# A change to a kernel

A Trainium2 kernel in raw Bass. Each change is traced through the code before it is run; then its result is given, and at the end why.

## The inputs

From the reference program:

~~~python
D_MODEL = 1024
BATCH = 1
SEQ = 256
DEPTH = 2
N_EVEN = (DEPTH + 1) // 2
N_ODD = DEPTH // 2
EPS = 1e-6
GDN_HEADS = D_MODEL // 256
GDN_DK = 128
GDN_DV = 128
GDN_CONV = 4
GDN_CHUNK = 64
SB_HEADS = D_MODEL // 128
SB_DH = 64
SB_BLOCK = 128
RET_HEADS = D_MODEL // 256
RET_DK = 256
RET_DV = 512
RET_CHUNK = 128
ROPE_BASE = 10000.0
FFN_HIDDEN = ((8 * D_MODEL // 3 + 255) // 256) * 256
GDN_QK = GDN_HEADS * GDN_DK
GDN_VW = GDN_HEADS * GDN_DV
SB_W = SB_HEADS * SB_DH
HYB_SPLITS = (GDN_QK, GDN_QK, GDN_VW, GDN_VW, GDN_HEADS, GDN_HEADS, SB_W, SB_W, SB_W)
HYB_IN = sum(HYB_SPLITS)
CONV_CH = 2 * GDN_QK + GDN_VW
MIX_W = GDN_VW + SB_W
RET_QK = RET_HEADS * RET_DK
RET_VW = RET_HEADS * RET_DV
RET_SPLITS = (RET_QK, RET_QK, RET_VW, RET_VW)
RET_IN = sum(RET_SPLITS)
MIX_WIDTH = D_MODEL
LRU_WIDTH = MIX_WIDTH // 2
LRU_BLOCKS = 8
LRU_BLOCK_DIM = LRU_WIDTH // LRU_BLOCKS
CONV_WIDTH = 4
LRU_C = 8.0
N_HEADS = 8
HEAD_DIM = (MIX_WIDTH - LRU_WIDTH) // N_HEADS
def setup_inputs(seed=0):
    out = dict(first_inputs(seed))
    for name, value in second_inputs(seed + 1).items():
        if name != "x":
            out[name + "_2"] = value
    return out
def setup_inputs(seed=0):
    import zlib
    import numpy as np
    out = dict(_drawn_inputs(seed))
    spreads = {}
    factors = {'sb_q_norm': 4.908,
     'sb_k_norm': 5.047,
     'lru_ba_2': 24.877,
     'lru_bx_2': 8.0,
     'cmp_pos_k_2': 33.556,
     'cmpk_b1_2': 50.342,
     'cmpk_b2_2': 64.0,
     'cmp_pos_v_2': 4.536,
     'cmpv_b1_2': 6.725,
     'cmpv_b2_2': 4.46,
     'gn_lru_g_2': 5.456,
     'gn_nsa_g_2': 5.116}
    for name, (base, spread) in spreads.items():
        noise = np.random.default_rng([zlib.crc32(name.encode()), seed]).standard_normal(out[name].shape)
        drawn = base * np.exp(spread * noise) if base else spread * noise
        out[name] = __import__('jax').numpy.asarray(drawn.astype(out[name].dtype))
    for name, factor in factors.items():
        out[name] = (out[name] * factor).astype(out[name].dtype)
    return out
~~~

## The kernel

This version passes the check below. Parts that the changes do not touch are left out, as marked.

~~~python
from contextlib import ExitStack
import numpy as np
import concourse.bass as bass
from concourse import mybir
F32 = mybir.dt.float32
F32R = mybir.dt.float32r
U32 = mybir.dt.uint32
ALU = mybir.AluOpType
AF = mybir.ActivationFunctionType
AX = mybir.AxisListType
P = 128
T = 256
# ... lines 13 to 35 left out
N_CST = _place(CST, [
    ("ident", 128), ("ones", 128), ("iota", 128), ("tri", 128),
# ... lines 38 to 53 left out
    def up(self, name=None):
        self.value += 1
        if name is not None:
            self.mark(name)
        return self.handle, 1
# ... lines 59 to 72 left out
    def then_inc(self, *a):
        return self
# ... lines 75 to 132 left out
def bc(v, shape):
    return v.to_broadcast(list(shape))
def quarter(i):
    return slice(i * 128, (i + 1) * 128)
def heads4(v):
    return v.rearrange("p (h t) -> p h t", h=4)
def program(nc, dr, out):
# ... lines 140 to 165 left out
    keepm, keepr = place("keep", 1024), place("keep_r", 1024, F32R, o_keep)
    o_oh = at[0]
    ohm, ohr0 = place("oh", 1024), place("oh_r0", 1024, F32R, o_oh)
# ... lines 169 to 175 left out
    ident, ones, iota, tri = (cst0[:, quarter(i)] for i in range(4))
    cact, epsc = small_v[:, 132:140], small_v[:, 140:141]
    gmat = gmem.rearrange("p (t e) -> p t e", t=T)
    def bank(i, k=1):
        return PS[:, i, :] if k == 1 else PS[:, i:i + k, :]
# ... lines 181 to 218 left out
    for l in range(2):
        units += [(dr["w_in2c"][l, i], UNIT) for i in MIX_COLS[0:8]]
        units += [(dr["w_in2a"][l][i][:, 0:280 * n], 280 * n) for i, n in enumerate((3, 3, 2))]
# ... lines 222 to 239 left out
    place_of = {j: k for k, j in enumerate(halved)}
# ... lines 241 to 264 left out
    Q = Trio("route", sem)
    Z = Trio("spread", sem)
    trios = [W, X, N, C, G, K, A, R, S, L, Q, Z]
# ... lines 268 to 291 left out
    ada_acc = {m: keepm[:, 512 * i:512 * i + 512] for i, m in enumerate(ADDED)}
# ... lines 293 to 295 left out
    M.back(m1)
    sk_qT, sk_kT = M.get(1024, (4, 256)), M.get(1024, (4, 256))
    sk_aT = M.get(3072, (8, 384))
    sk_ta, sk_sp = (v.rearrange("p a n -> p (a n)")[:, 0:768].rearrange("p (h t) -> p h t", h=2) for v in sqkv[0:2])
    gfour = [M.get(512, (4, 128)) for _ in range(23)]
    gsq = gfour[0:4]
    ktok, vb, vnew = gfour[4:6], gfour[6:8], gfour[8:10]
    ET, LT, AT = gfour[0:2], gfour[10:12], gfour[12:14]
    NT, Dm, DT = gfour[14:16], gfour[16:18], gfour[18:20]
    qd, wT, S1 = gfour[20], gfour[21], gfour[22]
    kbe, kdec = gfour[2], gfour[3]
    Xm = ET
    gb = M.get(8 * 9)
    g_, beta, gcs, gtot, eg, ekd, be = (gb[:, 8 * i:8 * i + 8] for i in range(7))
    g3, beta3, gc3, ekd3, be3 = (v.rearrange("p (a h) -> p a h", a=2) for v in (g_, beta, gcs, ekd, be))
    nf0 = ohm
    hy_tmp = gmem[:, 0:2048].rearrange("p (a n) -> p a n", a=2)
    M = Room(gmem, [(2 * FM * 256, 32768 - 10240)])
    ff_aux = M.get(NAUX * UNIT, (NAUX, UNIT))
    ff_b, ff_acc = M.get(1024, (2, 512)), M.get(1024, (2, 512))
    ff_h = M.get(2048, (2, 1024))
    sg = M.get(1024, (2, 2, 256))
    M = Room(gmem, [(0, 32768 - 10240)])
    rvqk = M.get(8192)
    rv = rvqk[:, 0:4096].rearrange("p (a n) -> p a n", a=2)
    rqk = [rvqk[:, 4096 + 2048 * i:6144 + 2048 * i].rearrange("p (k t) -> p k t", k=8) for i in range(2)]
    re_aux = M.get(NAUX * UNIT, (NAUX, UNIT))
    re_b, re_acc = M.get(1024, (2, 512)), M.get(1024, (2, 512))
    rcon = M.get(1536)
    cos, sin = rcon[:, 0:256], rcon[:, 256:512]
    dec = rcon[:, 512:1536].rearrange("p (h t) -> p h t", h=4)
    rgw = M.get(4096)
    rg = rgw.rearrange("p (a n) -> p a n", a=2)
    re_h = rgw[:, 0:2048].rearrange("p (a n) -> p a n", a=2)
    rest = M.get(2048)
    rtmp = [rest[:, 0:256], rest[:, 256:512]]
    rob = [v[:, 512 * i:512 * i + 512] for v in (keepm, ohm, crf, rcon) for i in range(2)]
    rAT = rest[:, 512:2048].rearrange("p (h t) -> p h t", h=4)
    re_tmp = rest.rearrange("p (a n) -> p a n", a=2)
    aux_of = [ff_aux, re_aux]
    FFN_BANKS = (0, 4, 6)
    bias_of, acc_of = [ff_b, re_b], [ff_acc, re_acc]
    M = Room(gmem, [(0, 32768)])
    M.get(3200)
    btok, b2v = M.get(280), M.get(128)
    al = [alr[:, 0:1024].rearrange("p (h s) -> p h s", h=8), alr[:, 1024:3072].rearrange("p (h s) -> p h s", h=8)]
    ident_r = alr[:, 3072:3200]
    ccon = M.get(246)
    cmpb = ccon[:, 0:240].rearrange("p (a h c) -> p a h c", a=2, h=8)
    cmpv, rmask = ccon[:, 240:242], ccon[:, 242:246]
    wab = M.get(1024, (8, 128))
    w1, w2 = M.get(4096, (32, 128)), M.get(256, (2, 128))
    nqT, kv = M.get(1024, (4, 256)), M.get(1024, (4, 256))
    vtok = M.get(560, (2, 280))
    lcb = M.get(4 * 259, (4, 259))
    gl, xc = M.get(1024, (4, 256)), M.get(1024, (4, 256))
    ra, ri, av = M.get(1024, (4, 256)), M.get(1024, (4, 256)), M.get(1024, (4, 256))
    a2 = lcb.rearrange("p m t -> p (m t)")[:, 0:1024].rearrange("p (m t) -> p m t", m=4)
    kin = M.get(1920, (2, 32, 30))
    hk = M.get(30)[0:64].rearrange("p (g c) -> p g c", g=2)
    hvm = M.get(256)
    hv4 = hvm[64:128].rearrange("p (g r c) -> p g r c", g=2, r=4)
    kcT, vct = M.get(30, (2, 15)), M.get(128)
    vcb = M.get(512, (2, 4, 64))
    onsa = M.get(1024, (2, 512))
    cscm = M.get(512)
    csc = cscm.rearrange("p (a h c) -> p a h c", a=2, h=8)
    pcT = M.get(512, (4, 128))
    cmx = M.get(48, (3, 2, 8))
    nmx, smx, ivx = M.get(32, (2, 2, 8)), M.get(32, (2, 2, 8)), M.get(32, (2, 2, 8))
    gates = M.get(48, (2, 24))
    gate3 = gates.rearrange("p a (h b) -> p a h b", b=3)
    ering, tring = [M.get(512) for _ in range(4)], [M.get(512) for _ in range(4)]
    nscr = M.get(512)
    assert M.spans[0][0] <= 32768 - 2048
    my = gmem[:, 32768 - 2048:32768].rearrange("p (a n) -> p a n", a=2)
    l1g, l1b = crf, ohm
    M = Room(gmem, [(16384, 32768)])
    skT, i16 = M.get(256, (2, 128)), M.get(16)
    pqT = gmem[:, 0:4096].rearrange("p (i t) -> p i t", i=16)
    sc2 = [M.get(2048, (16, 128)) for _ in range(2)]
    keep = keepm.rearrange("p (j t) -> p j t", j=4)
    gate_hi = keepr[:, 512:768]
    sv, si, sif = M.get(256, (16, 16)), M.get(256, (16, 16)), M.get(256, (16, 16))
    cand = M.get(640, (8, 80))
    cv, ci = M.get(128, (8, 16)), M.get(256)
    slot = M.get(384, (3, 128))
    big = M.get(2048, (128, 16))
    rsm = M.get(16)
    siu = si.bitcast(U32)
    cu3 = ci[:, 0:128].bitcast(U32).rearrange("p (h k) -> p h k", h=8)
    oh = [v.rearrange("p (j s n) -> p j s n", j=4, s=2) for v in (ohr0, ohr1)]
    oha = cr.rearrange("p (i j n) -> p i j n", i=2, j=4)
    ohaf = crf.rearrange("p (i j n) -> p i j n", i=2, j=4)
    gel = [xmem[:, i * 256:(i + 1) * 256] for i in range(8)]
    NGEL = 4
    def spills(l, e):
        return spilled[e % 8], 16 * ((16 if e % 8 < 4 else 15) * l + e // 8 + 1)
    def reloads(l, q):
        return back_in[q % 8], 16 * ((15 * l + q // 8) if q % 8 < 4 else (16 * l + q // 8 + 1))
    xo = xrf[:, 0:2048].rearrange("p (a n) -> p a n", a=2)
    l2g, l2b = xrf[:, 2048:3072], ohm
    ccr = cr.rearrange("p (i s t) -> p i s t", i=2, s=2)
    gabs = cr[:, 0:128].rearrange("p (s k n) -> p s k n", s=2, k=KD)
    def head(hh):
        return slice(64 * (hh // 4), 64 * (hh // 4) + 64), hh % 4
    lam8, lamt, qb8 = small_v[:, 76:84], small_v[:, 84:116], small_v[:, 116:124]
    rn, rt = small_v[:, 124:128], small_v[:, 128:132]
    BANKS = [(br, a, h0, 4 - 2 * a) for br, a in ((0, 1), (1, 1), (0, 0), (1, 0)) for h0 in range(0, 8, 4 - 2 * a)]
    def bank_of(st):
        br, a, h0, nh = BANKS[st]
        return br, a, h0, nh, 128 * (a + 1), st + 1 == len(BANKS) or BANKS[st + 1][0:2] != (br, a)
    pick, rest = [1.5, 1.0] * 8, [1.4] + [1.8, 1.0] * 4 + [0.8] + [1.2] * 12 + [0.7, 0.9, 2.0, 0.5]
    spread_ = [1.7, 0.75] * 34
    both = [v for i in range(68) for v in spread_[i:i + 1] + (pick + rest)[i:i + 1]]
    costs = pick[-4:] + rest + both + spread_
    PACE, done_ = [], 0
    for e in range(NEXP):
        n = 0
        while done_ + n < len(costs) and sum(costs[:done_ + n]) < sum(costs) * (e + 1) / (NEXP - 4):
            n += 1
        PACE.append(n)
        done_ += n
    def order(s):
        bg = Weave()
        s["prologue"]()
        s["first_sums"]()
        for i, (m, q) in enumerate(FIRST):
            s["modulate"](m, q)
            if i == 11:
                s["first_norm"](0)
        s["first_norm"](1)
        for p in range(6):
            for i in range(2):
                s["qkv"](p, i)
                bg.run(3)
            if p % 2:
                bg.add(s["conv"](p // 2))
        for i in range(4):
            s["gate_rows"](i)
            bg.run(3)
            if i in (1, 2):
                s["gab_rows"](i - 1)
        bg.finish()
        bg.add(s["gdn"]())
        for i, (m, q) in enumerate(SECOND):
            if i > 1:
                bg.run(3)
            s["modulate"](m, q)
        stick = s["stick"]()
        for c in range(3):
            for i in range(4):
                s["stick_rows"](c, i)
                bg.run(3)
            if c == 0:
                s["stick_q"]()
            if c == 1:
                bg.add(stick)
        for i, (m, q) in enumerate(THIRD):
            s["modulate"](m, q)
            if i % 2:
                bg.run(6)
            if i == 11:
                s["add_up"](ADDED[0])
        bg.until_done(stick)
# ... lines 461 to 610 left out
    def tensor_program(pe):
# ... lines 612 to 617 left out
        def mm(o, pairs, first=True, final=True, skip=False):
            for i, (a, b) in enumerate(pairs):
# ... lines 620 to 649 left out
        def row_unit(banks, src, i, of, n, kn, ku):
            j, hi, lo = next_unit()
            hi, lo = (v.rearrange("p (k n) -> p k n", k=kn) for v in (hi, lo))
            for a in range(2):
                ta = quarter(a)
# ... lines 655 to 658 left out
        def out_unit(b, src, k, k0, of):
            j, hi, lo = next_unit()
            for a in range(2):
                for n in range(2):
                    e = slice(512 * n, 512 * n + 512)
                    ins = mm3(bank(b + 2 * a + n), [(src[:, 0, k, quarter(a)], src[:, 1, k, quarter(a)],
                                                     hi[:, e], lo[:, e])], k == k0, k == of - 1, True)
            ins.then_inc(*W.pe.up(j))
        def out_last(b, c_of, ks, sig):
            pair = {}
            for a in range(2):
                for k in ks:
# ... lines 671 to 673 left out
                    for n in range(2):
                        e = slice(512 * n, 512 * n + 512)
                        ch, cl = c_of(k)
                        ins = mm3(bank(b + 2 * a + n), [(ch[:, quarter(a)], cl[:, quarter(a)], hi[:, e], lo[:, e])],
# ... lines 678 to 680 left out
                    elif k == ks[1]:
                        ins.then_inc(*X.pe.up(("half", sig)))
        def rows_of(src):
            return lambda k: (src[:, 0, k, :], src[:, 1, k, :])
        def turn4(b, src, t0, sig):
            for j in range(4):
                ins = pe.transpose(bank(b)[:, quarter(j)], src[:, t0 + 128 * j:t0 + 128 * j + 128], ident)
# ... lines 688 to 692 left out
        def modulate(m, q):
# ... lines 694 to 701 left out
            mm(bank(b), [(bc(cact[:, 2 * q + k:2 * q + k + 1], [P, P]), raws[j % NRAW][:, k * 512:(k + 1) * 512])
# ... lines 703 to 753 left out
        def gab_rows(step):
# ... lines 755 to 759 left out
            else:
                pe.wait_ge(*X.dve["gabT"])
                for a in range(2):
                    ins = pe.transpose(bank(2)[:, 8 * a:8 * a + 8], gabT[:, quarter(a)], ident[0:8, 0:8])
# ... lines 764 to 771 left out
        def gdn():
# ... lines 773 to 786 left out
            for a in range(2):
                for c, src in enumerate((k_, v_)):
# ... lines 789 to 791 left out
                    for hh in range(4):
                        ins = pe.transpose(bank(b)[:, quarter(hh)], src[:, hh, quarter(a)], ident)
# ... lines 794 to 796 left out
            for a in range(2):
                claim(7)
                for hh in range(4):
                    i = a * 4 + hh
                    ins = mm(bank(7)[:, quarter(hh)], [(bc(g_[:, i:i + 1], [P, P]), tri)])
# ... lines 802 to 805 left out
                for hh in range(4):
                    ins = mm(bank(4)[:, quarter(hh)], [(k_[:, hh, quarter(a)], k_[:, hh, quarter(a)])])
# ... lines 808 to 810 left out
                for hh in range(4):
                    i = a * 4 + hh
                    ins = mm(bank(5)[:, quarter(hh)], [(bc(beta[:, i:i + 1], [P, P]), ident)])
# ... lines 814 to 817 left out
                for hh in range(4):
                    ins = mm(bank(6)[:, quarter(hh)], [(k_[:, hh, quarter(a)], q_[:, hh, quarter(a)])])
# ... lines 820 to 823 left out
            for a in range(2):
                claim(4 + a)
                pe.wait_ge(*G.dve["DT", a, 6])
                for hh in range(4):
                    ins = mm(bank(4 + a)[:, quarter(hh)], [(DT[a][:, hh, :], vb[a][:, hh, :])])
# ... lines 829 to 832 left out
            for hh in range(4):
                ins = mm(bank(6)[:, quarter(hh)], [(kbe[:, hh, :], DT[1][:, hh, :])])
# ... lines 835 to 839 left out
            for hh in range(4):
                ins = mm(bank(7)[:, quarter(hh)], [(kdec[:, hh, :], vnew[0][:, hh, :])])
# ... lines 842 to 846 left out
            for hh in range(4):
                ins = mm(bank(4)[:, quarter(hh)], [(wT[:, hh, :], S1[:, hh, :])])
# ... lines 849 to 851 left out
            for a in range(2):
# ... lines 853 to 855 left out
                for hh in range(4):
# ... lines 857 to 859 left out
                    ins = mm(bank(5 + a)[:, quarter(hh)], pairs)
# ... lines 861 to 865 left out
        def levels(a):
            b1, b2 = 4 + 2 * a, 5 + 2 * a
            for lv in range(7):
# ... lines 869 to 873 left out
                for hh in range(4):
                    ins = mm(bank(b1)[:, quarter(hh)], [(NT[a][:, hh, :], ident if lv == 0 else Dm[a][:, hh, :])])
# ... lines 876 to 885 left out
                if lv < 6:
                    for hh in range(4):
                        mm(bank(b1)[:, quarter(hh)], [(DT[a][:, hh, :], Xm[a][:, hh, :])])
                    drained[b1] = G.dve["Dm", a, lv]
                for hh in range(4):
                    ins = mm(bank(b2)[:, quarter(hh)], [(Xm[a][:, hh, :], DT[a][:, hh, :])])
# ... lines 892 to 895 left out
        def stick():
            sq, sk, sv_ = sqkv
            yield
            for c, src in enumerate((sq, sk)):
# ... lines 900 to 931 left out
            for a in range(2):
                claim(2 + a)
                for hh in range(8):
                    e = slice(64 * hh, 64 * hh + 64)
                    pairs = [(sk_aT[:, hh, quarter(a)], sv_[:, 0, e])]
# ... lines 937 to 1013 left out
        def ret_products():
            pe.wait_ge(*R.dve["AT", 3])
            pe.wait_ge(*X.act["rv", 3, 1])
            for hh in range(4):
                for a in range(2):
# ... lines 1019 to 1021 left out
                    pairs = [(rAT[:, hh, quarter(a)], rv[:, 0, e])]
# ... lines 1023 to 1110 left out
        def cmp_scores(l):
# ... lines 1112 to 1115 left out
            for a in range(2):
                for m in range(4):
                    ins = mm(s8[:, a, m, :], [(nqT[:, m, quarter(a)], kcT.rearrange("p g c -> p (g c)"))])
            ins.then_inc(*S.pe.up(("s", l)))
            drained[6] = S.dve["s", l]
        def cmp_turn(l):
            claim(6)
            pe.wait_ge(*S.dve["p", l])
            for j in range(4):
                ins = pe.transpose(bank(6)[:, quarter(j)],
# ... lines 1126 to 1139 left out
        def att_scores(l, st):
# ... lines 1141 to 1146 left out
            for i in range(nh):
                pr, m = head(h0 + i)
                ins = mm(o[:, i, :], [(nqT[pr, m, quarter(a)], kv[pr, 1 + br, 0:w_])], False, i == nh - 1, True)
# ... lines 1150 to 1153 left out
        def att_turn(l, st):
# ... lines 1155 to 1157 left out
            for j in range(4):
                ins = pe.transpose(bank(b)[:, quarter(j)], ering[st % 4][:, quarter(j)], ident)
            ins.then_inc(*S.pe.up(("t", l, st)))
            drained[b] = (S.dve, S.act)[st % 2]["t", l, st]
        def att_values(l, st):
# ... lines 1163 to 1166 left out
            for i in range(nh):
                hh, v0 = h0 + i, 128 * br + 64 * ((h0 + i) // 4)
                ins = mm(bank(7)[:, 64 * hh:64 * hh + 64],
                         [(tring[st % 4][:, quarter(i * (a + 1) + s_)], vtok[:, s_, v0:v0 + 64]) for s_ in range(a + 1)])
# ... lines 1171 to 1180 left out
        def lru_norm(l):
            claim(5)
            pe.wait_ge(*L.act["sq", l])
            for a in range(2):
                ins = mm(bank(5)[:, a:a + 1], [(ra[:, m, quarter(a)], ones[:, 0:1]) for m in range(4)])
# ... lines 1186 to 1196 left out
        def first_half(l, a, units_):
            for k, j, hi, lo in units_:
                for n in range(2):
                    e = slice(512 * n, 512 * n + 512)
                    ins = mm3(bank(2 + 2 * a + n), [(xr[:, 0, k, quarter(a)], xr[:, 1, k, quarter(a)], hi[:, e], lo[:, e])],
# ... lines 1202 to 1238 left out
        def scan(l):
            pe.wait_ge(sub_in[l], 32)
            for p in range(8):
# ... lines 1242 to 1244 left out
                for a in range(2):
                    for c in range(2):
                        ins = mm(bank(b)[:, quarter(2 * a + c)], [(pqT[:, 2 * p + c, quarter(a)], skT[:, c, :])])
# ... lines 1248 to 1252 left out
        def router(l, a):
# ... lines 1254 to 1257 left out
            for j in range(3):
                ins = pe.transpose(bank(3)[:, quarter(j)], slot[:, j, :], ident)
            ins.then_inc(*Q.pe.up(("slot", l, a)))
            drained[3] = Q.dve["keep", l, a]
            yield
        def spread(l, a):
            pe.wait_ge(*Q.dve["keep", l, a])
            for i in range(34):
                yield
                if 0 < i < 33:
                    g = (i - 1) % 2
                    claim(4 + 2 * g, 5 + 2 * g)
                    pe.wait_ge(*Z.dve["oh", l, a, i - 1])
                    pe.wait_ge(*Z.act["oh", l, a, i - 1])
                    for j in range(4):
                        ins = mm(bank(4 + 2 * g + j // 2)[:, 256 * (j % 2):256 * (j % 2) + 256],
                                 [(oha[:, g, j, :], oh[g][:, j].rearrange("p s n -> p (s n)"))])
                    ins.then_inc(*Z.pe.up((l, a, i - 1)))
                    drained[4 + 2 * g] = drained[5 + 2 * g] = Z.dve["g", l, a, i - 1]
# ... lines 1277 to 1283 left out
        def peer_v(l, e):
# ... lines 1285 to 1292 left out
            for a in range(2):
                for n in range(2):
                    v = slice(n * 512, (n + 1) * 512)
                    ins = mm3(bank(2 * a + n), [(ccr[:, c, 0, quarter(a)], ccr[:, c, 1, quarter(a)], hi[:, v], lo[:, v])],
# ... lines 1297 to 1315 left out
    def scalar_program(act):
# ... lines 1317 to 1352 left out
        def hi_of(tag, dst, a, g, b):
            act.wait_ge(*N.pe[tag, "t", a, g])
            f(dst[:, 0, 4 * g:4 * g + 4, quarter(a)], bank(b).rearrange("p (k t) -> p k t", k=4),
# ... lines 1356 to 1491 left out
        def stick():
# ... lines 1493 to 1499 left out
            for c, dst in enumerate((sk_qT, sk_kT)):
# ... lines 1501 to 1554 left out
        def ffn_gate(l, m):
            s_ = sg[:, m % 2, 0, :]
            act.wait_ge(*X.dve["sum", l, m])
            f(s_, s_, AF.Silu).then_inc(*X.act.up(("silu", l, m)))
# ... lines 1559 to 1637 left out
        def cmp_hidden(l):
            act.wait_ge(*S.pe["h", l])
            for i in range(2):
# ... lines 1641 to 1644 left out
                else:
                    act.wait_ge(*zeroed[l, "hv"])
                    f(hv4[:, :, :, 0:15], bc(h.unsqueeze(2), [64, 2, 4, 15]), AF.Gelu_apprx_tanh,
# ... lines 1648 to 1656 left out
        def lru_decay(l):
            for j, (dst, bias) in enumerate(((ra, "ba"), (ri, "bx"))):
# ... lines 1659 to 1764 left out
        def spread(l, a):
            act.wait_ge(*Q.dve["keep", l, a])
            for i in range(34):
                if i < 32:
                    g = i % 2
                    if i > 1:
                        act.wait_ge(*Z.pe[l, a, i - 2])
                    elif a:
                        act.wait_ge(*Z.pe[l, 0, 30 + i])
                    for j in range(4):
                        tk = 128 * a + 4 * i + j
                        f(ohaf[:, g, j, :], iota, AF.Square, bias=keep[:, 1, tk:tk + 1]).then_inc(*Z.act.up())
                    act.wait_ge(*Z.act.now)
                    f(oha[:, g, :, :], ohaf[:, g, :, :], AF.Relu, scale=-1.0,
                      bias=1.0).then_inc(*Z.act.up(("oh", l, a, i)))
                if i > 1:
                    g, t4 = 4 + 2 * (i % 2), 128 * a + 4 * (i - 2)
                    act.wait_ge(*Z.pe[l, a, i - 2])
                    f(gmat[:, t4:t4 + 4, :].rearrange("p (b j) e -> p b j e", b=2),
                      bank(g, 2).rearrange("p b (j s e) -> p b j s e", j=2, s=2)[:, :, :, 1, :],
                      AF.Copy).then_inc(*Z.act.up(("g", l, a, i - 2)))
# ... lines 1786 to 1834 left out
    def vector_program(dve):
        ahead = Ahead()
        def ts(o, a, s1, s2, op0, op1=None):
            if op1 is None:
                return dve.tensor_scalar(o, a, s1, None, op0)
            return dve.tensor_scalar(o, a, s1, s2, op0, op1)
        def tt(o, a, b, op):
            return dve.tensor_tensor(o, a, b, op)
        def stt(o, a, s, b, op0, op1):
            return dve.scalar_tensor_tensor(out=o, in0=a, scalar=s, in1=b, op0=op0, op1=op1)
        def own(T_):
            dve.wait_ge(*T_.dve.now)
        def split(step=1):
            for j in ahead.to_split(step):
# ... lines 1849 to 1857 left out
                for a_, b_, c_ in first:
                    stt(lo[:, a_:b_], raws[j % NRAW][:, a_:b_], c_, hi[:, a_:b_].bitcast(F32), ALU.mult, ALU.subtract)
                if c is None:
                    tt(lo[:, a:b], raws[j % NRAW][:, a:b], hi[:, a:b].bitcast(F32), ALU.subtract).then_inc(*W.dve.up(j))
                else:
                    stt(lo[:, a:b], raws[j % NRAW][:, a:b], c, hi[:, a:b].bitcast(F32), ALU.mult,
# ... lines 1864 to 1866 left out
        def zero(v, shape=None):
            o = ones[:, 0:1]
            for _ in range(len(shape or ()) - 2):
                o = o.unsqueeze(2)
            return ts(v, bc(o, shape or [v.shape[0], v.shape[1]]), 0.0, None, ALU.mult)
        def root(T_, name, v, scale, eps):
            own(T_)
            ts(v, v, scale, eps, ALU.mult, ALU.add).then_inc(*T_.dve.up((name, "var")))
            dve.wait_ge(*T_.act[name, "root"])
            dve.reciprocal(v, v).then_inc(*T_.dve.up((name, "rstd")))
        def inverse_root(T_, name, v, scale, eps):
            own(T_)
            ts(v, v, scale, eps, ALU.mult, ALU.add).then_inc(*T_.dve.up((name, "var")))
            dve.wait_ge(*T_.act[name, "root"])
        def newton(T_, name, y, v, t):
# ... lines 1882 to 1884 left out
            ts(y.bitcast(U32), t.bitcast(U32), -1.0, float(0x5f3759df), ALU.mult, ALU.add).then_inc(*T_.dve.up())
            for i in range(3):
# ... lines 1887 to 1889 left out
                stt(t, t, -0.5, v, ALU.mult, ALU.mult).then_inc(*T_.dve.up())
                own(T_)
                stt(y, t, 1.5, y, ALU.add, ALU.mult).then_inc(*T_.dve.up(name if i == 2 else None))
        def softplus(T_, name, v, tmp):
# ... lines 1894 to 1896 left out
            stt(a, v, -1.0, v, ALU.mult, ALU.max).then_inc(*T_.dve.up((name, "abs")))
            dve.wait_ge(*T_.act[name, "exp"])
            ts(w, a, 1.0, None, ALU.add).then_inc(*T_.dve.up((name, "w")))
            dve.wait_ge(*T_.act[name, "ln"])
            ts(w, w, -1.0, None, ALU.add).then_inc(*T_.dve.up())
            own(T_)
            ts(m, w, 0.0, None, ALU.is_equal).then_inc(*T_.dve.up())
# ... lines 1904 to 1914 left out
            stt(v, v, 0.0, q, ALU.max, ALU.add).then_inc(*T_.dve.up((name, "sp")))
        def lo_of(tag, dst, a, g, b):
            d = dst[:, :, 4 * g:4 * g + 4, quarter(a)]
# ... lines 1918 to 1920 left out
        def prologue():
            dve.wait_ge(start_in, 16)
            dve.wait_ge(col_in, 16)
            ts(epsc, ones[:, 0:1], EPS, None, ALU.mult).then_inc(*G.dve.up("epsc"))
# ... lines 1925 to 1927 left out
            for l in range(2):
                ts(lam8[:, 4 * l:4 * l + 4], col(f"lam{l}", 0, 4), -1.0, None, ALU.mult).then_inc(*L.dve.up())
                ts(qb8[:, 4 * l:4 * l + 4], col(f"bin{l}", 8, 4), 0.125, None, ALU.mult).then_inc(*L.dve.up())
            softplus(L, "lam", lam8, lamt)
            own(L)
            ts(lam8, lam8, -8.0, None, ALU.mult).then_inc(*L.dve.up("lam"))
        def first_sums():
            v, t, y = (small_v[:, i:i + 2] for i in (2, 4, 0))
            dve.wait_ge(*N.act["hyb", "sq", 1])
            ts(v, v, 1.0 / D, EPS, ALU.mult, ALU.add).then_inc(*N.dve.up())
            newton(N, ("hyb", "rstd"), y, v, t)
        def modulate(m, q):
# ... lines 1940 to 1943 left out
            if m in ADDED:
# ... lines 1945 to 1947 left out
                for k in range(2):
                    r, c = raws[j % NRAW][:, k * 512:(k + 1) * 512], cact[:, 2 * q + k:2 * q + k + 1]
                    if q + k == 0:
                        ts(acc, r, c, None, ALU.mult).then_inc(*X.dve.up())
                    else:
                        own(X)
                        stt(acc, r, c, acc, ALU.mult, ALU.add).then_inc(*X.dve.up(("used", j) if k else None))
                if q == 3:
                    X.dve.mark(("acc", m))
            elif q == 3:
# ... lines 1958 to 1964 left out
                if m in (2, 3):
                    own(X)
                    stt(d, d, 1.0, hy_nm[:, 512 * (m - 2):512 * (m - 2) + 512], ALU.add,
# ... lines 1968 to 1971 left out
                    for a in range(2):
                        stt(hy_h[:, a, e], x[:, a, e], small_v[:, a:a + 1], hy_aa[:, e], ALU.mult,
# ... lines 1974 to 1986 left out
        def stick_q():
            tmp = sk_aT.rearrange("p h t -> p (h t)")[:, 0:1024]
            dve.wait_ge(hyb_in, 112)
            stt(sbq, sbq, 0.125, sbk, ALU.mult, ALU.mult).then_inc(*K.dve.up())
# ... lines 1991 to 1996 left out
        def ada_norm(tag):
# ... lines 1998 to 2009 left out
            for a in range(2):
                v = ss[:, a:a + 1]
                dve.wait_ge(*N.act[tag, "sq", a])
                ts(v, v, 1.0 / D, EPS, ALU.mult, ALU.add).then_inc(*N.dve.up((tag, "var", a)))
# ... lines 2014 to 2017 left out
                for g in range(2):
                    e = slice(512 * g, 512 * g + 512)
                    stt(h[:, a, e], h[:, a, e], v, sh[:, e], ALU.mult, ALU.add).then_inc(*N.dve.up((tag, "h", a, g)))
# ... lines 2021 to 2030 left out
        def conv(c):
            dve.wait_ge(*X.act["qkv", 2 * c + 1])
            own(C)
            for m in range(4):
                d = qkv[c][:, m, :]
                for j in range(4):
                    wc = col("hconv", j * 12 + c * 4 + m)
                    s = hy_cb[c][:, m, j:j + 256]
                    if j == 0:
                        ts(d, s, wc, None, ALU.mult).then_inc(*C.dve.up())
                    else:
                        own(C)
                        stt(d, s, wc, d, ALU.mult, ALU.add).then_inc(*C.dve.up(("cv", c) if m == j == 3 else None))
# ... lines 2044 to 2061 left out
        def gdn():
# ... lines 2063 to 2065 left out
            tt(g3, gab[:, :, 0:4], bc(dtb.unsqueeze(1), [P, 2, 4]), ALU.add).then_inc(*G.dve.up())
            dve.wait_ge(*X.act["gate", 1])
            for a in range(2):
                g4 = gate[:, a, :].rearrange("p (h e) -> p h e", h=4)
                tt(g4, g4, bc(gdnn.unsqueeze(1), [P, 4, 128]), ALU.mult).then_inc(*G.dve.up("gate" if a else None))
# ... lines 2071 to 2075 left out
            stt(g3, g3, -1.0, bc(nea.unsqueeze(1), [P, 2, 4]), ALU.mult, ALU.mult).then_inc(*G.dve.up("g"))
            for i in range(4):
# ... lines 2078 to 2081 left out
                stt(v, v, f, tmp, ALU.mult, ALU.mult).then_inc(*G.dve.up("unit qk" if i == 3 else None))
# ... lines 2083 to 2091 left out
            for a in range(2):
                yield
                dve.wait_ge(*G.pe["tok", a, 1])
                tt(vb[a], heads4(bank(6)), bc(beta3[:, a, :].unsqueeze(2), [P, 4, 128]),
# ... lines 2096 to 2099 left out
            tt(kbe, ktok[1], bc(be3[:, 1, :].unsqueeze(2), [P, 4, 128]), ALU.mult).then_inc(*G.dve.up())
            tt(kdec, ktok[0], bc(ekd3[:, 0, :].unsqueeze(2), [P, 4, 128]), ALU.mult).then_inc(*G.dve.up())
            for a in range(2):
                dve.wait_ge(*G.pe["gr", a])
                gr = heads4(bank(7))
                for hh in range(4):
                    i = a * 4 + hh
                    stt(ET[a][:, hh, :], gr[:, hh, :], gcs[:, i:i + 1], maskneg, ALU.subtract,
# ... lines 2108 to 2142 left out
            for a in range(2):
                for hh in range(4):
                    i, e = 4 * a + hh, slice(128 * hh, 128 * hh + 128)
                    stt(oab[:, a, e], oab[:, a, e], ss[:, i:i + 1], gate[:, a, e], ALU.mult,
                        ALU.mult).then_inc(*G.dve.up(("done", a) if hh == 3 else None))
                yield
        def masked(a, lv):
            mask = bc(con[:, 4 + lv, :].unsqueeze(1), [P, 4, 128])
            own(G)
            tt(NT[a], LT[a], mask, ALU.mult).then_inc(*G.dve.up(("NT", a, lv)))
        def levels(a):
            idb = bc(ident.unsqueeze(1), [P, 4, 128])
# ... lines 2155 to 2176 left out
        def stick():
# ... lines 2178 to 2185 left out
            for c in range(2):
                v = sqkv[c].rearrange("p a (h e) -> p (a h) e", e=64)
                tt(v, v, bc(ss[:, 16 * c:16 * c + 16].unsqueeze(2), [P, 16, 64]),
                   ALU.mult).then_inc(*K.dve.up("k" if c else None))
                if c == 0:
                    own(K)
                    tt(v, v, bc(sbq.unsqueeze(1), [P, 16, 64]), ALU.mult).then_inc(*K.dve.up("q"))
            yield
            for c, dst in enumerate((sk_qT, sk_kT)):
# ... lines 2195 to 2197 left out
            mk = bc(sbmask.unsqueeze(1), [P, 2, 128])
# ... lines 2199 to 2204 left out
            for g0 in range(0, 8, 2):
# ... lines 2206 to 2209 left out
                stt(sk_sp, z, 0.0, sk_ta, ALU.max, ALU.add).then_inc(*K.dve.up())
# ... lines 2211 to 2218 left out
                ts(sk_aT[:, g0:g0 + 2, :], z, 0.0, None, ALU.min).then_inc(*K.dve.up(("min", g0)))
# ... lines 2220 to 2222 left out
        def hybrid_turn(g):
# ... lines 2224 to 2229 left out
            stt(top(2), top(2), 1.0, nf0, ALU.add, ALU.mult).then_inc(*X.dve.up())
        def residual(name, gt, tmp):
            ahead.step()
            for a in range(2):
                dve.wait_ge(*(done() if a else X.pe["half", name]))
# ... lines 2235 to 2247 left out
        def mods(part):
            own_b, acc = bias_of[part], acc_of[part]
            def row_(n):
                if is_scale(n):
# ... lines 2252 to 2255 left out
                    stt(d, bank(3 if part == 0 else 7), 1.0, d, ALU.add, ALU.mult).then_inc(*A.dve.up(("row", n)))
            dve.wait_ge(*A.dve["zero", part])
            for n in MOD_PARTS[part]:
                i = n % 2
                for q in range(4):
# ... lines 2261 to 2267 left out
                    for k in range(2):
                        if q + k:
                            own(A)
                        stt(acc[:, i, :], slot_[:, k * 512:(k + 1) * 512], cact[:, 2 * q + k:2 * q + k + 1],
# ... lines 2272 to 2288 left out
        def ffn_product(l, m):
            s_ = sg[:, m % 2]
            dve.wait_ge(*X.act["silu", l, m])
            tt(s_[:, 0, :], s_[:, 0, :], s_[:, 1, :], ALU.mult).then_inc(*X.dve.up(("gu", l, m)))
# ... lines 2293 to 2343 left out
        def ret_root():
            ss = small_v[:, 0:8]
            dve.wait_ge(*R.act["sq", 3, 1])
            ts(ss, ss, 1.0 / 512, EPS, ALU.mult, ALU.add).then_inc(*R.dve.up())
            newton(R, "rstd", small_v[:, 16:24], ss, small_v[:, 8:16])
        def ret_scale(j):
# ... lines 2350 to 2353 left out
            stt(v, rob[j], small_v[:, 16 + 4 * a + hh:17 + 4 * a + hh], v, ALU.mult, ALU.mult).then_inc(*R.dve.up(("og", j)))
# ... lines 2355 to 2376 left out
        def mix_conv(l, m):
# ... lines 2378 to 2380 left out
            for j in range(4):
                s, wc = lcb[:, m, j:j + 256], col(f"conv{l}", j * 4 + m)
                if j == 0:
                    ts(d, s, wc, col(f"convb{l}", m), ALU.mult, ALU.add).then_inc(*L.dve.up())
                else:
                    own(L)
                    stt(d, s, wc, d, ALU.mult, ALU.add).then_inc(*L.dve.up(("xc", l) if m == j == 3 else None))
        def cmp_hidden(l):
            pass
        def cmp_out(l):
# ... lines 2391 to 2395 left out
            tt(vcb, bc(vct.rearrange("p (g e) -> p g e", g=2).unsqueeze(2), [P, 2, 4, 64]),
               bc(rmask.unsqueeze(1).unsqueeze(3), [P, 2, 4, 64]), ALU.mult).then_inc(*S.dve.up(("vcb", l)))
        def lru_gates(l):
            pass
        def lru_decay(l):
            dve.wait_ge(*L.act["r", l, 0])
            tt(ra, ra, bc(lam8[:, 4 * l:4 * l + 4].unsqueeze(2), [P, 4, 256]), ALU.mult).then_inc(*L.dve.up(("ra", l)))
# ... lines 2403 to 2406 left out
        def lru_input(l):
            dve.wait_ge(*L.act["a2", l])
            stt(ra, a2, 1.0, ra, ALU.add, ALU.mult).then_inc(*L.dve.up(("u2", l)))
# ... lines 2410 to 2424 left out
        def lru_norm(l):
            dve.wait_ge(*L.pe["ss", l])
            ts(rt[:, 0:2], bank(5)[:, 0:2], 1.0 / 512, LN_EPS, ALU.mult, ALU.add).then_inc(*L.dve.up(("ss", l)))
            newton(L, ("rms", l), rn[:, 0:2], rt[:, 0:2], rt[:, 2:4])
        def cmp_scores(l):
# ... lines 2430 to 2441 left out
            tt(e, e, bc(mx.unsqueeze(3), [P, 2, 8, 15]), ALU.subtract).then_inc(*S.dve.up(("d", l)))
        def cmp_weights(l):
# ... lines 2444 to 2453 left out
            tt(inv, inv, bc(cmpv.unsqueeze(2), [P, 2, 8]), ALU.mult).then_inc(*S.dve.up())
            own(S)
            tt(e, e, bc(inv.unsqueeze(3), [P, 2, 8, 15]), ALU.mult).then_inc(*S.dve.up(("p", l)))
# ... lines 2457 to 2476 left out
        def att_values(l, st):
# ... lines 2478 to 2491 left out
            tt(tmp, bank(7).rearrange("p (h e) -> p h e", h=8), bc(inv.unsqueeze(2), [P, 8, 64]),
# ... lines 2493 to 2497 left out
        def mix_sum_a(l, n):
# ... lines 2499 to 2501 left out
            for a in range(2):
                v = my[:, a, 512 * n:512 * n + 512]
                stt(v, bank(a), rn[:, a:a + 1], v, ALU.mult, ALU.add).then_inc(*X.dve.up(("out a", l, n, a)))
# ... lines 2505 to 2514 left out
        def layer_norm(tag, src, g, b_, split_):
# ... lines 2516 to 2524 left out
            for a in range(2):
                dve.wait_ge(*(done() if a else X.pe["half", tag]))
                for i in range(2):
                    v = src[:, a, 512 * i:512 * i + 512]
                    if tag[0] == "l1":
                        stt(v, bank(2 + 2 * a + i), rn[:, 2 + a:3 + a], v, ALU.mult,
                            ALU.add).then_inc(*X.dve.up(("mix out", tag[1], 2 * a + i)))
                    else:
                        stt(v, xo[:, a, 512 * i:512 * i + 512], ALPHA, bank(2 * a + i), ALU.mult,
# ... lines 2534 to 2540 left out
                ts(mv[:, 2 * a + 1:2 * a + 2], mv[:, 2 * a + 1:2 * a + 2], 1.0, LN_EPS, ALU.mult,
                   ALU.add).then_inc(*N.dve.up((tag, "var", a)))
            for a in range(2):
# ... lines 2544 to 2546 left out
                stt(x[:, a, :], src[:, a, :], mv[:, 2 * a:2 * a + 1], g, ALU.subtract, ALU.mult).then_inc(*N.dve.up())
                own(N)
                stt(x[:, a, :], x[:, a, :], mv[:, 2 * a + 1:2 * a + 2], b_, ALU.mult,
# ... lines 2550 to 2561 left out
        def scan(l):
            dve.wait_ge(sub_in[l], 32)
            ts(rsm, i16, 0.0, None, ALU.mult).then_inc(*Q.dve.up())
# ... lines 2565 to 2569 left out
        def top16(heads, rows_of):
            for h in heads:
                pair = rows_of(h)
                at_ = [Q.dve.now, Q.dve.now]
                for step in range(5):
                    if step == 3:
                        yield
                    for r, (vals, v16, i16_) in enumerate(pair):
                        dve.wait_ge(*at_[r])
                        if step in (0, 3):
                            ins = dve.max(v16[:, 8 * (step // 3):8 * (step // 3) + 8], vals)
                        elif step in (1, 4):
                            o = 8 * (step // 4)
                            ins = dve.max_index(i16_[:, o:o + 8], v16[:, o:o + 8], vals)
                        else:
                            ins = dve.match_replace(vals, v16[:, 0:8], vals, -3.0e38)
                        ins.then_inc(*Q.dve.up())
                        at_[r] = Q.dve.now
                yield
        def router(l, a):
            if a:
                yield from top16(list(range(8)), lambda p: pair_of(a, p))
            own(Q)
            dve.tensor_copy(sif, siu).then_inc(*Q.dve.up())
            s4 = sv.rearrange("p (h c) k -> p h c k", c=2)
            tt(cand[:, :, 0:16], bc(s4[:, :, 0, 0:1], [P, 8, 16]), s4[:, :, 1, :], ALU.add).then_inc(*Q.dve.up())
            tt(cand[:, :, 16:72].rearrange("p h (a b) -> p h a b", a=7), bc(s4[:, :, 0, 1:8].unsqueeze(3), [P, 8, 7, 8]),
               bc(s4[:, :, 1, 0:8].unsqueeze(2), [P, 8, 7, 8]), ALU.add).then_inc(*Q.dve.up())
            yield
            tt(cand[:, :, 72:80], s4[:, :, 0, 8:16], bc(s4[:, :, 1, 0:1], [P, 8, 8]), ALU.add).then_inc(*Q.dve.up())
            yield
            own(Q)
            yield from top16([0, 2, 4, 6], lambda h: [(cand[:, hh, :], cv[:, hh, :], cu3[:, hh, :]) for hh in (h, h + 1)])
            cf = ci[:, 0:128].bitcast(U32)
            hi = ci[:, 128:256].bitcast(U32)
            past, ix, jx = slot[:, 0, :], slot[:, 1, :], slot[:, 2, :]
            own(Q)
            ts(hi, cf, -8.0, 0.0, ALU.add, ALU.max).then_inc(*Q.dve.up())
            ts(past, cf, -72.0, 0.0, ALU.add, ALU.max).then_inc(*Q.dve.up())
            own(Q)
            dve.tensor_single_scalar(hi, hi, 3, ALU.logical_shift_right).then_inc(*Q.dve.up())
            own(Q)
            stt(ix, hi, 1.0, hi, ALU.min, ALU.add).then_inc(*Q.dve.up())
            own(Q)
            stt(jx, ix, -8.0, cf, ALU.mult, ALU.add).then_inc(*Q.dve.up())
            tt(hi, hi, past, ALU.add).then_inc(*Q.dve.up())
            own(Q)
            tt(cf, jx, past, ALU.subtract).then_inc(*Q.dve.up())
            f3 = sif.rearrange("p (h c) k -> p h c k", c=2)
            for c, src in ((0, hi), (1, cf)):
                fl = slot[:, 2, :]
                own(Q)
                dve.tensor_copy(fl, src).then_inc(*Q.dve.up())
                own(Q)
                for g in range(2):
                    r = slice(64 * g, 64 * g + 64)
                    tt(big[:, r, :], bc(fl[:, r].unsqueeze(2), [P, 64, 16]), bc(i16.unsqueeze(1), [P, 64, 16]),
                       ALU.is_equal).then_inc(*Q.dve.up())
                    yield
                own(Q)
                for g in range(2):
                    bh = big[:, 64 * g:64 * g + 64, :].rearrange("p (h s) k -> p h s k", h=4)
                    tt(bh, bh, bc(f3[:, 4 * g:4 * g + 4, c, :].unsqueeze(2), [P, 4, 16, 16]),
                       ALU.mult).then_inc(*Q.dve.up())
                    yield
                own(Q)
                for g in range(2):
                    r = slice(64 * g, 64 * g + 64)
                    dve.tensor_reduce(slot[:, c, r], big[:, r, :], AX.X, ALU.add).then_inc(*Q.dve.up())
                    yield
            gt = slot[:, 2, :].rearrange("p (h k) -> p h k", h=8)
            own(Q)
            tt(gt, cv, bc(cv[:, :, 0:1], [P, 8, 16]), ALU.subtract).then_inc(*Q.dve.up(("cv", l, a)))
            yield
            dve.wait_ge(*Q.act["gate", l, a])
            dve.tensor_reduce(rsm[:, 0:8], gt, AX.X, ALU.add).then_inc(*Q.dve.up())
            own(Q)
            dve.reciprocal(rsm[:, 8:16], rsm[:, 0:8]).then_inc(*Q.dve.up())
            own(Q)
            tt(gt, gt, bc(rsm[:, 8:16].unsqueeze(2), [P, 8, 16]), ALU.mult).then_inc(*Q.dve.up())
            own(Q)
            ts(slot[:, 1, :], slot[:, 1, :], -1.0, None, ALU.mult).then_inc(*Q.dve.up(("slot", l, a)))
            yield
            yield
            dve.wait_ge(*Q.pe["slot", l, a])
            dve.tensor_copy(keep[:, 0:2, quarter(a)],
                            bank(3)[:, 0:256].rearrange("p (j t) -> p j t", j=2)).then_inc(*Q.dve.up())
            dve.tensor_copy(gate_hi[:, quarter(a)], bank(3)[:, 256:384]).then_inc(*Q.dve.up())
            own(Q)
            tt(keep[:, 3, quarter(a)], bank(3)[:, 256:384], gate_hi[:, quarter(a)].bitcast(F32),
               ALU.subtract).then_inc(*Q.dve.up(("keep", l, a)))
            yield
        def spread(l, a):
            dve.wait_ge(*Q.dve["keep", l, a])
            for i in range(34):
                if i < 32:
                    g = i % 2
                    if i > 1:
                        dve.wait_ge(*Z.pe[l, a, i - 2])
                    elif a:
                        dve.wait_ge(*Z.pe[l, 0, 30 + i])
                    elif g:
# ... lines 2672 to 2680 stand in the diff
                    g = 4 + 2 * (i % 2)
                    dve.wait_ge(*Z.act["g", l, a, i - 2])
                    d = gmat[:, t4:t4 + 4, :].rearrange("p (b j) e -> p b j e", b=2)
                    tt(d, d, bank(g, 2).rearrange("p b (j s e) -> p b j s e", j=2, s=2)[:, :, :, 0, :],
                       ALU.add).then_inc(*Z.dve.up(("g", l, a, i - 2)))
                yield
        def peer_u(l, e):
            split()
        def weigh(l, e):
            if e < 4:
                dve.wait_ge(*X.act["gelu", l, BACK[e]])
            else:
                dve.wait_ge(*reloads(l, e))
            if e == 0:
                own(Z)
            tt(gel[e % 8], gel[e % 8], gmat[:, :, BACK[e]], ALU.mult).then_inc(*X.dve.up(("w", l, e)))
        def halve(l, e):
            dve.wait_ge(*X.act["c", l, e])
            tt(ccr[:, e % 2, 1, :], gel[e % 8], ccr[:, e % 2, 0, :].bitcast(F32),
               ALU.subtract).then_inc(*X.dve.up(("c", l, e)))
        def peer_turn(l):
            weigh(l, 0)
            halve(l, 0)
            weigh(l, 1)
        def peer_v(l, e):
            if e + 2 < NEXP:
                weigh(l, e + 2)
            if e + 1 < NEXP:
                halve(l, e + 1)
                split()
        def peer_end(l):
            pass
        order({"prologue": prologue, "first_sums": first_sums, "first_norm": first_norm, "modulate": modulate, "ada_norm": ada_norm, "qkv": qkv_, "conv": conv,
               "gate_rows": gate_rows, "gab_rows": gab_rows, "stick_rows": stick_rows, "gdn": gdn, "stick_q": stick_q, "stick": stick, "add_up": add_up,
               "hybrid_turn": hybrid_turn, "hybrid_out": hybrid_out, "mods": mods, "ffn_in": ffn_in,
               "ffn_out": ffn_out_, "ret_qk": ret_qk, "ret_scores": ret_scores, "ret_v": ret_v,
               "ret_products": ret_products, "ret_g": ret_g, "ret_root": ret_root, "ret_scale": ret_scale, "ret_turn": ret_turn, "ret_out": ret_out_,
               "mix_start": mix_start, "mix_col": mix_col, "mix_rows": mix_rows, "mix_conv": mix_conv,
               "cmp_hidden": cmp_hidden, "cmp_out": cmp_out, "cmp_scores": cmp_scores, "cmp_turn": cmp_turn,
               "cmp_values": cmp_values, "lru_gates": lru_gates, "lru_decay": lru_decay, "lru_powers": lru_powers,
               "lru_input": lru_input, "lru_scan": lru_scan, "lru_y": lru_y, "lru_norm": lru_norm,
               "att_scores": att_scores, "att_exp": att_exp, "att_turn": att_turn, "att_values": att_values,
               "mix_out_a": mix_out_a, "mix_sum_a": mix_sum_a, "nsa_turn": nsa_turn, "mix_half": mix_half, "mix_out": mix_out,
               "layer_norm": layer_norm, "peer_start": peer_start, "peer_q": peer_q, "scan": scan,
               "router": router, "spread": spread, "peer_u": peer_u, "peer_turn": peer_turn, "peer_v": peer_v,
               "peer_end": peer_end})
    def sync_program(sp):
        n_load = [0]
        def load():
            j = n_load[0]
            n_load[0] += 1
            if j >= NU:
                return
            if j >= NRAW:
                k = j - NRAW
                sp.wait_ge(*(X.dve["used", k] if k in added else (W.pe if k in plain else W.dve)[k]))
            src, n = units[j]
            sp.dma_start(raws[j % NRAW][:, 0:n], src).then_inc(raw_in[j % NRAW], 16)
        def reload(l, e):
            if e >= NEXP:
                return
            if e == 4:
                sp.wait_ge(*Z.dve["g", l, 1, 31])
            if e >= 8:
                sp.wait_ge(*X.dve["c", l, e - 8])
            sp.wait_ge(*spills(l, BACK[e]))
            sp.dma_start(gel[e % 8], gs[BACK[e]]).then_inc(back_in[e % 8], 16)
        for j in range(NRAW):
            load()
        for j in range(NU):
            for l in range(2):
                if j == base_v[l] - NEXP - 16:
                    sp.wait_ge(*N.dve[("l1", l), "x", 1])
                    sp.dma_start(xs, xmem).then_inc(xs_out[l], 16)
                if j == base_v[l] - 1:
                    for e in range(4, 8):
                        reload(l, e)
                if base_v[l] < j < base_v[l] + NEXP:
                    reload(l, j - base_v[l] + 7)
            load()
# ... lines 2761 to 2764 left out
    def pool_program(pool):
# ... lines 2766 to 2782 left out
        def aux(part):
            load(top(5 if part == 0 else 8), row("nm1" if part == 0 else "nf1"), nm1_in)
            for n in MOD_PARTS[part]:
# ... lines 2786 to 2791 left out
                load(bias_of[part][0:1, n % 2, :], dr["rows"][o:o + 512].unsqueeze(0), bias_in[n % 2])
# ... lines 2793 to 2805 left out
        for l in range(2):
# ... lines 2807 to 2823 left out
            for i, (src, pos) in enumerate(((0, "posk"), (3, "posv"))):
                for g in range(2):
                    r = slice(64 * g, 64 * g + 64)
                    k4 = kv[r, src, :].rearrange("p (c l) -> p l c", l=16)
                    for half in range(2):
                        pb = bc(col(f"{pos}{l}", 16 * half, 16)[r].unsqueeze(2), [64, 16, 15])
                        if i + g + half:
                            pool.wait_ge(*kin_made.now)
                        pool.tensor_tensor(kin[r, i, 16 * half:16 * half + 16, 15 * g:15 * g + 15],
                                           k4[:, :, half:half + 15], pb,
                                           ALU.add).then_inc(*kin_made.up(l if i + g + half == 3 else None))
# ... lines 2835 to 2842 left out
            pool.wait_ge(*Z.dve["g", l, 1, 31])
# ... lines 2844 to 2870 left out
def constants():
# ... lines 2872 to 2878 left out
    put("iota", np.tile(i, (P, 1)))
# ... lines 2880 to 2924 left out
def arrays_of(inp):
# ... lines 2926 to 2954 left out
    for l in range(2):
# ... lines 2956 to 2964 left out
        for j, n in enumerate("kv"):
# ... lines 2966 to 2974 left out
        for j, n in enumerate(("lru_wa_2", "lru_wx_2")):
# ... lines 2976 to 3020 left out
~~~

## The check

Each version is built for the chip and then run in the instruction-level simulator with its race detector on. The run must end, and the outputs must be finite and agree with the reference within bounds. A version can fail by a data race, a semaphore race, a deadlock, NaN or inf, wrong values, a read of memory that it has not written, or a refusal by the build. The simulator fills memory that was never written with NaN and refuses most reads of bytes that still belong to an earlier tile.

## Change 1, to the kernel above

~~~diff
--- before.py
+++ after.py
@@ -2672,9 +2672,9 @@
                         dve.wait_ge(xs_out[l], 16)
                     for j in range(4):
                         tk = slice(128 * a + 4 * i + j, 128 * a + 4 * i + j + 1)
-                        for s_, half in enumerate((gate_hi.bitcast(F32), keep[:, 3, :])):
-                            ts(oh[g][:, j, s_, :], iota, keep[:, 0, tk], half[:, tk], ALU.is_equal,
-                               ALU.mult).then_inc(*Z.dve.up(("oh", l, a, i) if j == 3 and s_ else None))
+                        stt(oh[g][:, j, :, :], bc(iota.unsqueeze(1), [P, 2, 128]), keep[:, 0, tk],
+                            bc(keep[:, 2:4, tk], [P, 2, 128]), ALU.is_equal,
+                            ALU.mult).then_inc(*Z.dve.up(("oh", l, a, i) if j == 3 else None))
                 yield
                 if i > 1:
                     t4 = 128 * a + 4 * (i - 2)
~~~

### Trace

1. The single hunk is in the VectorE `spread`. Two `ts` per `j` (`s_` = 0, 1), which read `gate_hi.bitcast(F32)` and `keep[:, 3, :]` as pointer scalars, become one `stt`. It writes `oh[g][:, j, :, :]`, with in0 the broadcast `iota`, scalar `keep[:, 0, tk]` and in1 `bc(keep[:, 2:4, tk], [P, 2, 128])`. It touches `ohr0`/`ohr1`, `keepm`/`keepr` and the count of `Z.dve`.

2. Shapes. `oh` is `"p (j s n) -> p j s n", j=4, s=2` over 1024 elements, so n = 128 and the output is [128, 2, 128]. In0 is [128, 1, 128] broadcast to [128, 2, 128]. `keep` is `"p (j t) -> p j t", j=4` over 1024, so t = 256, and `keep[:, 2:4, tk]` is [128, 2, 1] with step 256, broadcast on the last dim. All three shapes agree, each with two free dims.

3. Legality. All operands are in SBUF. Both tensor inputs and the scalar start at partition 0, so the equal-start-partition check of the Trainium skill, "VectorE: DVE Perf Modes", is met. `kin_made`-style Pool work aside, the second SBUF input can only block on the shared port, which costs time and changes no value. An F32R output from `stt` with fp32 inputs has the same form as `stt(lo[:, a_:b_], raws..., c_, hi...bitcast(F32), ...)`. A stride-0 last dim appears in the `tt` calls of `router`, but no printed `stt` has both tensor inputs broadcast, so a small build risk stays open.

4. Which bytes does `keep[:, 2, tk]` name? Elements 512 + tk of `keepm`. `gate_hi = keepr[:, 512:768]`, and `keepr` is placed at `o_keep`, apparently the start of `keepm` (the definition of `o_keep` is left out). With l=0, a=0, i=0, j=0: tk = 0, and in1 reads `keepm` elements 512 and 768. At a=0, i=31, j=3: tk = 127, elements 639 and 895. At a=1, i=31, j=3: tk = 255, elements 767 and 1023. All lie inside 1024, and the addresses equal those of the old `half[:, tk]`.

5. Who writes these bytes, and under which name? `router` writes `keep[:, 0:2, quarter(a)]` and `keep[:, 3, quarter(a)]` under `keep`. The third quarter is written by `dve.tensor_copy(gate_hi[:, quarter(a)], bank(3)[:, 256:384])`, that is under `keep_r`. The old code read it back as `gate_hi.bitcast(F32)`, still the tensor `keep_r`, and so does `tt(keep[:, 3, ...], ..., gate_hi[...].bitcast(F32), ...)`. The new code reads it under `keep`. No printed line in `router` writes `keep[:, 2, :]` under that name.

6. Was `keepm[:, 512:768]` ever written as `keep`? Yes, earlier: `ada_acc` takes `keepm[:, 512 * i:512 * i + 512]`, and `rob` takes `keepm[:, 512:1024]` at i = 1. So the range is not NaN-filled under `keep`. The latest writer before `spread` is nevertheless `keep_r`. Two behaviours are possible: the simulator shares the bytes and returns the gate's high half, or it counts them as owned by `keep_r` and refuses a read through `keep`.

7. Do the printed lines show cross-name reads being allowed? `oha` (view of `cr`) and `ohaf` (view of `crf`): ScalarE writes `ohaf` and reads `ohaf`, then writes `oha`, and TensorE reads `oha`. Each read uses its writer's name. `halve` reads `ccr[...].bitcast(F32)` rather than `crf`. `split` reads `hi[...].bitcast(F32)`. `nf0 = ohm` and `l1g = crf` are loaded in lines left out. Every printed read keeps to the name that wrote the bytes, and the old loop built its pair from two names although `keep[:, 2, :]` was at hand. The check states that most reads of bytes that still belong to an earlier tile are refused. The new in1 is the one read that crosses names.

8. Ordering. `dve.wait_ge(*Q.dve["keep", l, a])` opens `spread`. That mark sits on the last `tt` of `router`, which follows `own(Q)` after both copies, so the `gate_hi` write has completed. The write-after-read on `oh[g]` is still guarded by `Z.pe[l, a, i - 2]`, `Z.pe[l, 0, 30 + i]` and `xs_out[l]`, none of them removed.

9. Semaphore counts. `Z.dve` now rises by 4 per trip for the one-hot part instead of 8. The mark `("oh", l, a, i)` moves from value 8 to value 4 on the first trip. TensorE waits by name, `Z.dve["oh", l, a, i - 1]`, on a counter that only VectorE increments in its in-order queue, so the named value covers all four `stt`. The four write disjoint `j` slices, and no literal count of `Z.dve` is printed.

10. Values, if the bytes are shared: (iota == keep0) × keep[2 or 3] gives the same numbers as before, with s = 0 the high half and s = 1 the low half.

11. Weighing. Ordering, counts, shapes and arithmetic close. The open fault is in steps 5 to 7: on the first trip (l=0, a=0, i=0, j=0) the `stt` reads element 512 as `keep` while `keep_r` last wrote it, on every schedule. A build refusal of the double broadcast is possible but less supported. A pass needs the simulator to tolerate the alias. The forecast is a refused read of another tile's bytes.

Verdict before the run: it reads memory that it has not written, or goes out of bounds (chance of passing: 27 in 100).

### Result

The version read memory that it had not written, or went out of bounds.

~~~text
RuntimeError: Attempt to read data for sbuf tensor keep_63 (id: 20) accessed memory that's potentially conflicting with
  - keep_r_64 (line 148, 
~~~

## Trying a fix

Steps 5 to 7 found this fault: the read through `keep_63` is `keep[:, 2:4, tk]`, and `keep_r_64` owns its first half, written as `gate_hi`. The message is cut after line 148. One name must own both gate halves; `keep_r` can take the low half.

~~~diff
--- before.py
+++ after.py
@@ -377,4 +377,5 @@
     keep = keepm.rearrange("p (j t) -> p j t", j=4)
     gate_hi = keepr[:, 512:768]
+    gate_pair = keepr[:, 512:1024].rearrange("p (s t) -> p s t", s=2)
     sv, si, sif = M.get(256, (16, 16)), M.get(256, (16, 16)), M.get(256, (16, 16))
     cand = M.get(640, (8, 80))
@@ -2657,5 +2658,5 @@
             dve.tensor_copy(gate_hi[:, quarter(a)], bank(3)[:, 256:384]).then_inc(*Q.dve.up())
             own(Q)
-            tt(keep[:, 3, quarter(a)], bank(3)[:, 256:384], gate_hi[:, quarter(a)].bitcast(F32),
+            tt(gate_pair[:, 1, quarter(a)], bank(3)[:, 256:384], gate_hi[:, quarter(a)].bitcast(F32),
                ALU.subtract).then_inc(*Q.dve.up(("keep", l, a)))
             yield
@@ -2674,5 +2675,5 @@
                         tk = slice(128 * a + 4 * i + j, 128 * a + 4 * i + j + 1)
                         stt(oh[g][:, j, :, :], bc(iota.unsqueeze(1), [P, 2, 128]), keep[:, 0, tk],
-                            bc(keep[:, 2:4, tk], [P, 2, 128]), ALU.is_equal,
+                            bc(gate_pair.bitcast(F32)[:, :, tk], [P, 2, 128]), ALU.is_equal,
                             ALU.mult).then_inc(*Z.dve.up(("oh", l, a, i) if j == 3 else None))
                 yield
~~~

Both halves are now written and read as `keep_r`, at the same addresses and behind the same waits, so the conflict closes. The low half is now rounded to F32R one step earlier; `oh` is F32R already and the one-hot factor is 0 or 1, so values should hold. No count or space total changes. The small remaining risk is a race reported over the strided pair read, or a fault hidden so far. Chance of passing: 86 in 100.

The patched version passed the check.

The run confirms that the conflict is gone and the values stay within bounds; the patched version was not run on a chip. The patch keeps the merged `stt`. It only quiets the check over names: addresses, waits and order are as before, except that the low half now goes through an F32R output earlier. Its hunks were tested together, so none is proven alone. The message names tensors, not the instruction, so the link to `keep[:, 2:4, tk]` comes from the code.

## Why change 1 failed

The rule comes from the check and the message: the simulator refuses most reads, this `stt`'s included, of bytes that belong to another tensor, even at the right address. Before the change, each half was read under its writer's name: `gate_hi.bitcast(F32)` and `keep[:, 3, :]`. By the code, a chip would not be harmed by the aliased read: the bytes are the right ones, ordered by `own(Q)` and `dve.wait_ge(*Q.dve["keep", l, a])`.

The trace in hindsight. Step 5 decided it; step 7 chose refusal over sharing, and both hold.

The result settles step 6: the read is refused although the range was, by the printed views, earlier used as `keep`. Step 3's doubt on an `stt` with both tensor inputs broadcast is closed for the build and the simulator, since the patched version keeps that form; on a chip it is not run. Step 4 rested on the left-out `o_keep`; the message bears out the overlap.

To carry over. When two tensors are placed over the same SBUF bytes and a change alters what a read or a write covers, or the name it goes through (here by merging two reads into one access pattern), check that every element of each read was last written under the tensor name that now reads it.
